# A change to a kernel

A Trainium2 kernel in raw Bass. Each change is traced through the code before it is run; then its result is given, and at the end why.

## The inputs

From the reference program:

~~~python
D_MODEL = 1024
BATCH = 1
SEQ = 256
DEPTH = 2
HEAD_DIM = 64
POOL_WINDOWS = (2, 4, 8, 16)
POOL_GROUPS = 4
POOL_GROUP_DIM = 64
POOL_WIDTH = POOL_GROUPS * POOL_GROUP_DIM
DIFF_HEADS = 4
DIFF_V_DIM = 2 * HEAD_DIM
DIFF_QK_WIDTH = DIFF_HEADS * 2 * HEAD_DIM
DIFF_WIDTH = DIFF_HEADS * DIFF_V_DIM
SB_HEADS = 4
SB_WIDTH = SB_HEADS * HEAD_DIM
FOX_HEADS = 4
FOX_WIDTH = FOX_HEADS * HEAD_DIM
N_BRANCHES = 4
BRANCH_WIDTHS = (POOL_WIDTH, DIFF_WIDTH, SB_WIDTH, FOX_WIDTH)
MIX_WIDTH = POOL_WIDTH + DIFF_WIDTH + SB_WIDTH + FOX_WIDTH
IN_SPLITS = (POOL_WIDTH,
             DIFF_QK_WIDTH, DIFF_QK_WIDTH, DIFF_WIDTH,
             SB_WIDTH, SB_WIDTH, SB_WIDTH,
             FOX_WIDTH, FOX_WIDTH, FOX_WIDTH, FOX_HEADS,
             N_BRANCHES * D_MODEL)
D_IN = sum(IN_SPLITS)
D_FF = -(-(8 * D_MODEL) // (3 * 256)) * 256
Q_BLOCK = 128
ROPE_THETA = 10000.0
NORM_EPS = 1e-6
kernel_name = 'hybrid_gated_parallel_mixers'
_drawn_inputs = setup_inputs
def setup_inputs(seed: int = 0) -> dict:
    key = jax.random.key(seed)
    ks = jax.random.split(key, 22)
    branch_row_scale = jnp.concatenate(
        [jnp.full((w,), w ** -0.5, jnp.float32) for w in BRANCH_WIDTHS])[:, None]
    return {
        'x': _normal(ks[0], (BATCH, SEQ, D_MODEL), 1.0),
        'attn_norm': 1.0 + _normal(ks[1], (DEPTH, D_MODEL), 0.02),
        'ffn_norm': 1.0 + _normal(ks[2], (DEPTH, D_MODEL), 0.02),
        'w_in': _normal(ks[3], (DEPTH, D_MODEL, D_IN), D_MODEL ** -0.5),
        'b_gate': _normal(ks[4], (DEPTH, N_BRANCHES, D_MODEL), 0.1),
        'b_forget': 3.0 + _normal(ks[5], (DEPTH, FOX_HEADS), 0.5),
        'pool_w': _normal(ks[6], (DEPTH, POOL_GROUPS, POOL_GROUP_DIM, POOL_GROUP_DIM), POOL_GROUP_DIM ** -0.5),
        'pool_scale': 1.0 + _normal(ks[7], (DEPTH, POOL_WIDTH), 0.02),
        'diff_q_norm': 1.0 + _normal(ks[8], (DEPTH, HEAD_DIM), 0.02),
        'diff_k_norm': 1.0 + _normal(ks[9], (DEPTH, HEAD_DIM), 0.02),
        'diff_subln': 1.0 + _normal(ks[10], (DEPTH, DIFF_V_DIM), 0.02),
        'lam_q1': _normal(ks[11], (DEPTH, HEAD_DIM), 0.1),
        'lam_k1': _normal(ks[12], (DEPTH, HEAD_DIM), 0.1),
        'lam_q2': _normal(ks[13], (DEPTH, HEAD_DIM), 0.1),
        'lam_k2': _normal(ks[14], (DEPTH, HEAD_DIM), 0.1),
        'fox_q_norm': 1.0 + _normal(ks[15], (DEPTH, HEAD_DIM), 0.02),
        'fox_k_norm': 1.0 + _normal(ks[16], (DEPTH, HEAD_DIM), 0.02),
        'w_branch': _normal(ks[17], (DEPTH, MIX_WIDTH, D_MODEL), 1.0) * branch_row_scale,
        'w_out': _normal(ks[18], (DEPTH, D_MODEL, D_MODEL), D_MODEL ** -0.5),
        'w_ffn_up': _normal(ks[19], (DEPTH, D_MODEL, 2 * D_FF), D_MODEL ** -0.5),
        'w_ffn_down': _normal(ks[20], (DEPTH, D_FF, D_MODEL), D_FF ** -0.5),
    }
def setup_inputs(seed=0):
    import zlib
    import numpy as np
    out = dict(_drawn_inputs(seed))
    spreads = {}
    factors = {'ffn_norm': 3.148,
     'pool_scale': 4.962,
     'diff_q_norm': 5.343,
     'diff_k_norm': 5.142,
     'diff_subln': 5.259,
     'lam_q1': 2.732,
     'lam_q2': 2.81,
     'lam_k2': 2.675,
     'fox_q_norm': 8.0,
     'fox_k_norm': 8.0}
    for name, (base, spread) in spreads.items():
        noise = np.random.default_rng([zlib.crc32(name.encode()), seed]).standard_normal(out[name].shape)
        drawn = base * np.exp(spread * noise) if base else spread * noise
        out[name] = __import__('jax').numpy.asarray(drawn.astype(out[name].dtype))
    for name, factor in factors.items():
        out[name] = (out[name] * factor).astype(out[name].dtype)
    return out
~~~

## The kernel

This version passes the check below. Parts that the changes do not touch are left out, as marked.

~~~python
import math
from contextlib import ExitStack
import numpy as np
import concourse.bass as bass
from concourse import mybir
F32 = mybir.dt.float32
F32R = mybir.dt.float32r
BF16 = mybir.dt.bfloat16
I32 = mybir.dt.int32
ALU = mybir.AluOpType
ACT = mybir.ActivationFunctionType
AX_X = mybir.AxisListType.X
P = 128
TT = 2
SEQ = TT * P
DEPTH = 2
D = 1024
KD = D // P
HD = 64
# ... lines 20 to 72 left out
for _u, (_n, _k) in enumerate(UNITS):
    FIRST.setdefault(ITEMS[_n][0], _u)
LAST = {ITEMS[_n][0]: _u for _u, (_n, _k) in enumerate(UNITS)}
GROUPS = {FIRST["dq"]: 4, LAST[("out", 1)] - 3: 4, FIRST[("ffg", 0)]: 4, U - 4: 4}
# ... lines 77 to 81 left out
AHEAD = 4
# ... lines 83 to 87 left out
JOBS = [("diff", h) for h in range(4)] + [("fox", p) for p in range(2)]
def timetable(*entries):
    table = {}
    for slot, stage, *args in entries:
        table.setdefault(slot, []).append((stage, *args))
    return table
MIXING_PE = [
    (14, "sb_scores", 0), (18, "sb_sums", 0), (20, "sb_out", 0), (20, "sb_scores", 1),
    (23, "sb_sums", 1), (24, "tr_qk", "dk"), (25, "sb_out", 1), (25, "scores", "diff", 0), (30, "tr_probs", "diff", 0),
    (30, "scores", "diff", 1), (30, "pv", "diff", 0), (35, "cum"), (35, "scores", "diff", 2), (35, "tr_probs", "diff", 1),
    (37, "scores", "diff", 3), (37, "pv", "diff", 1), (39, "tr_probs", "diff", 2), (39, "tr_fox", "fq"), (39, "tr_fox", "fk"),
    (39, "pv", "diff", 2), (39, "tr_forget"), (42, "tr_probs", "diff", 3), (42, "scores", "fox", 0), (42, "pv", "diff", 3),
    (47, "tr_probs", "fox", 0), (47, "scores", "fox", 1), (47, "pool_a"), (47, "pv", "fox", 0), (50, "pool_b"),
    (52, "tr_probs", "fox", 1), (54, "tr_diff", 1), (56, "tr_diff", 0), (56, "pv", "fox", 1), (68, "tr_merged", 0),
# ... lines 102 to 110 left out
QK_BANKS = {"dq": "TO", "dk": "AB"}
def stage_parts(stage, *args):
# ... lines 113 to 117 left out
    if stage == "tr_fox":
        return [((stage, args[0]), {"fq": "A", "fk": "B"}[args[0]])]
    if stage in ("cum", "pool_a", "pool_b", "tr_forget"):
        return [((stage,), "T")]
    if stage in ("sb_scores", "sb_sums"):
# ... lines 123 to 126 left out
        kind, h = args
        return [((stage, kind, h), "AB")]
    if stage == "tr_probs":
        return [((stage, *args), "T" if args[0] == "diff" else "TO")]
# ... lines 131 to 135 left out
        return [((stage, args[0], t), ("AB", "TO")[args[0]][t]) for t in range(TT)]
    raise ValueError(stage)
STAGE_EVENTS = [e for e, _ in stage_parts(*PE_NEXT)]
for _u in range(U):
    for _s in PE_TIMETABLE.get(_u, []) + PE_MID.get(_u, []):
        STAGE_EVENTS += [e for e, _ in stage_parts(*_s)]
QUAD = 32
NQUAD = P // QUAD
# ... lines 144 to 174 stand in the diff
    (33, "maxima", "diff", 2), (36, "gate", 1), (37, "softmax", "diff", 2), (37, "maxima", "diff", 3),
    (37, "pv_evac", "diff", 1), (38, "fox_evac", "fk"), (39, "pv_evac", "diff", 2), (39, "fox_evac", "fq"),
    (39, "softmax", "diff", 3), (40, "gate", 2), (41, "maxima", "fox", 0), (41, "softmax", "fox", 0),
    (42, "pv_evac", "diff", 3), (44, "gate", 3), (47, "maxima", "fox", 1), (48, "diff_norm"), (48, "pv_evac", "fox", 0),
    (49, "softmax", "fox", 1), (49, "gate", 4), (49, "pool_evac_b"), (52, "gate", 5), (54, "diff_evac", 1),
    (56, "diff_evac", 0), (56, "gate", 6), (57, "pv_evac", "fox", 1), (60, "gate", 7), (69, "merged_evac", 0),
    (71, "merged_evac", 1)]
def evacuations(mixing, *branches):
# ... lines 183 to 191 left out
    for p in range(NPAIR):
        ffn += [(FIRST[("ffu", p)], "ff_gate", p)]
    ffn += [(FF_DONE[NPAIR], "ff_gate", NPAIR)]
    for p, u in enumerate(FF_DONE):
        ffn += [(u, "ff_up", p), (FF_TURN[p], "act_turn", p), (FF_TURN[p] + 6, "act_evac", p)]
# ... lines 197 to 199 left out
    return sorted(norms + mixing + list(branches) + ffn, key=lambda e: e[0])
# ... lines 201 to 205 left out
def evac_events(order):
    out = []
    for _, *s in order:
        if s[0] == "norm_evac":
            out += [("norm", *s[1:])]
        elif s[0] == "pool_evac_b":
            out += [("pool", 0), ("pool", 1)]
        elif s[0] == "sb_evac":
            out += [("sb", s[1])]
        elif s[0] == "pv_evac" and s[1] == "fox":
            out += [("fox", s[2])]
        elif s[0] == "diff_evac":
            out += [("diff", s[1])]
        elif s[0] == "merged_evac":
            out += [("merged", s[1], t) for t in range(TT)]
        elif s[0] == "act_evac":
            out += [("act", s[1], t) for t in range(TT)]
    return out
def constant_blocks():
    q = np.arange(P)
    key, col = q[:, None], q[None, :]
    blocks = {}
    blocks["ident"] = np.eye(P)
    blocks["causal"] = np.where(col > key, NEG, 0.0)
    blocks["strict_neg"] = np.where(key >= col, NEG, 0.0)
    blocks["minus_upto"] = (key <= col) * -1.0
    blocks["minus_from"] = (key >= col) * -1.0
    blocks["minus_ones"] = -np.ones((P, P))
# ... lines 234 to 238 left out
    ss = np.concatenate([-sin, sin], 1).reshape(TT, P, HD)
    blocks["cos"] = cc.transpose(1, 0, 2).reshape(P, -1)
    blocks["sin"] = ss.transpose(1, 0, 2).reshape(P, -1)
    lam = [0.8 - 0.6 * math.exp(-0.3 * layer) for layer in range(DEPTH)]
    blocks["lam"] = np.tile(np.array(lam), (P, 1))
    blocks["one_minus_lam"] = np.tile(1.0 - np.array(lam), (P, 1))
    src, dst = np.arange(SEQ)[:, None], np.arange(SEQ)[None, :]
    assert REACH >= P + max(POOL_WINDOWS) - 1
    for g, w in enumerate(POOL_WINDOWS):
        band = ((src <= dst) & (src > dst - w)) / np.minimum(dst + 1, w) - (src == dst)
        blocks[f"band0_{g}"] = band[0:P, 0:REACH]
        blocks[f"band1_{g}"] = band[P:, P:]
    return {n: np.ascontiguousarray(b, dtype=np.float32) for n, b in blocks.items()}
def build(nc, x, attn_norm, ffn_norm, w_in, b_gate, w_branch, w_out, w_ffn_up, w_ffn_down, consts, params, turned_x, out):
# ... lines 253 to 259 left out
    with ExitStack() as ctx:
        def sb(name, shape, dt=F32, stack=ctx, align=32):
            return stack.enter_context(nc.sbuf_tensor(name, shape, dt, align_bytes=align))
        event_order, more_in_first = {}, {}
        first_norm = {("norm", "attn", t, b): 4 * (b + 1) for t in range(TT) for b in range(2)}
        def signal(name, events, more=0):
            events = list(events)
            semaphore = ctx.enter_context(nc.semaphore(name))
            event_order[id(semaphore)] = {e: i + 1 for i, e in enumerate(events)}
# ... lines 269 to 271 left out
        def nth(semaphore, layer, event):
            order_in_layer = event_order[id(semaphore)]
            if layer == 0 and event in first_norm:
                return first_norm[event]
            return layer * len(order_in_layer) + order_in_layer[event] + more_in_first[id(semaphore)]
# ... lines 277 to 281 left out
        x_sb = sb("x_sb", [P, TT, D])
        hT = [sb("hT_hi", [P, KD, SEQ], F32R, align=LINE), sb("hT_lo", [P, KD, SEQ], F32R, align=LINE)]
        wide = sb("wide", [P, TT, 4 * D])
# ... lines 285 to 307 left out
        fg = sb("fg", [P, 5, 8])
        mixing = ExitStack()
        oT = [sb("oT_hi", [P, 10, SEQ], F32R, mixing, LINE), sb("oT_lo", [P, 10, SEQ], F32R, mixing, LINE)]
        queries = [sb(f"queries_{part}", [P, 4, SEQ], F32R, mixing, LINE) for part in ("hi", "lo")]
        keys = [sb(f"keys_{part}", [P, 4, SEQ], F32R, mixing) for part in ("hi", "lo")]
        qT = {"dq": queries, "dk": keys, "fq": queries, "fk": keys}
        sT = keys
        sticks = ExitStack()
# ... lines 316 to 325 stand in the diff
                   .rearrange("p h (t f) -> p t h f", t=TT) for i, w in enumerate(("fq", "fk"))}
        forgetsT = {"fq": queries[0][:, 2, :], "fk": keys[0][:, 2, :]}
# ... lines 328 to 336 stand in the diff
        ffn_area.close()
        def scratch(t, n, width=512):
            return wide[:, t, 2048 + n * 512:2048 + n * 512 + width]
        XN, TA, TB, SQ = range(4)
        def xn(which, t):
            at, width = {"dq": (2048, 512), "dk": (0, 512), "fq": (512, 256), "fk": (768, 256), "fox": (512, 512)}[which]
            return wide[:, t, at:at + width]
        pool_u = [v_s[:, t, :] for t in range(TT)]
        pooledT = foxes["fq"][:, :, :]
        first_gain = wide[:, 0, 0:KD]
        first_x = wide[:, 0, KD:KD + KD * SEQ].rearrange("p (k q) -> p k q", k=KD)
        def hn(t):
            return wide[:, t, 0:D]
        gain_row = {"ffn": wide[:, 0, D:2 * D], "attn": wide[:, 1, D:2 * D]}
        def merged(t):
            return wide[:, t, 0:D]
        def ff_tmp(t, p, width):
            return wide[:, t, 2048 + 1024 * (p % 2):2048 + 1024 * (p % 2) + width]
        def quads(words):
            return words.rearrange("p (g t k q) -> p g t k q", g=NQUAD, t=TT, k=4)
# ... lines 357 to 366 stand in the diff
            return part[:, blocks[0]:blocks[1], t * P:(t + 1) * P].rearrange("p k (g q) -> p k g q", g=NQUAD)
        def act_blocks(p):
            return 4 * p, 4 * p + FF_BLOCKS[p]
        def ff_act(t, p, width):
            return wide[:, t, 2560 + 1024 * (p % 2):2560 + 1024 * (p % 2) + width]
        def c(name):
            a, w = ccol[name]
            return con[:, a:a + w]
# ... lines 375 to 403 left out
        squares = signal("squares", [(w, t) for w in ("dq", "dk", "fq", "fk") for t in range(TT)])
        normed = signal("normed", [(w, t) for w in ("dq", "dk", "fox") for t in range(TT)])
        rotated = signal("rotated", [(w, t) for w in ("dq", "dk", "fq", "fk") for t in range(TT)])
# ... lines 407 to 412 left out
        turned = [(w, t) for w in ("dq", "dk") for t in range(TT)] + ["fq", "fk"]
        qkT_ready = signal("qkT_ready", turned)
        forgetsT_ready = signal("forgetsT_ready", ["both"])
        qkT_hi = signal("qkT_hi", turned)
# ... lines 417 to 420 left out
        sb_sp = signal("sb_sp", range(2))
        sb_hi = signal("sb_hi", range(2))
        sb_lo = signal("sb_lo", range(2))
        sb_w = signal("sb_w", range(2))
        v_ready = signal("v_ready", [(v, t) for v in ("sv", "fv", "dv") for t in range(TT)])
# ... lines 426 to 448 left out
        turned_stages = list(TURN_AT) + [("act", p) for p in range(NPAIR + 1)]
        spread_stages = [s for s in turned_stages if s not in BY_DRAM]
        block_turned = signal("block_turned", turned_stages)
        block_spread = signal("block_spread", spread_stages)
        rows_out = signal("rows_out", BY_DRAM)
        rows_back = signal("rows_back", BY_DRAM)
        dram_rows = {stage: nc.dram_tensor(f"rows_{stage}", (NQUAD, QUAD, NQUAD, 2 * D // 8), F32, kind="Internal").ap() for stage in BY_DRAM}
        def wait_spread(engine, layer, stage):
            if stage in BY_DRAM:
# ... lines 458 to 463 stand in the diff
            else:
                engine.wait_ge(unit_done, nth(unit_done, layer, LAST[name]))
        def released_by(name, t):
            return {
                "dq": (normed, ("dq", t)), "pf": (u_ready, t), "dk": (normed, ("dk", t)), "ss": (ss_staged, t),
                "svfq": (squares, ("fq", t)), "fkfv": (squares, ("fk", t)), "dv": (v_ready, ("dv", t)),
                "gate": (gate_ready, (name[1], t)), "branch": (gated, (*name[1:], t)),
                "out": (x_out, (t, name[1])), "down": (x_down, (t, name[1])),
# ... lines 472 to 475 left out
        def _(sp):
            filled = [0] * RAW
            def load_unit(g):
# ... lines 479 to 481 left out
                if g >= RAW:
                    sp.wait_ge(lo_ready, nth(lo_ready, *divmod(g - RAW, U)))
                rows = weights[matrix][layer, k * P:(k + 2) * P, :].rearrange("(k p) n -> p k n", p=P)
                at = 0
                for c0, w in columns:
                    sp.dma_start(raw[:, g % RAW, :, at:at + w], rows[:, :, c0:c0 + w]).then_inc(raw_loaded[g % RAW], 16)
                    at += w
                    filled[g % RAW] += 16
            def load_parameters(layer):
                sp.dma_start(parameters[:, :], params[layer]).then_inc(params_loaded, 16)
            def load_turned_x(e):
                part = slice(KD + e * 2 * SEQ, KD + (e + 1) * 2 * SEQ)
                sp.dma_start(wide[:, 0, part], turned_x[:, part]).then_inc(turned_x_loaded[e], 16)
            def load_x(t):
                sp.dma_start(x_sb[:, t, :], x[0, t * P:(t + 1) * P, :]).then_inc(x_loaded[t], 16)
            sp.dma_start(wide[:, 0, 0:KD + SEQ], turned_x[:, 0:KD + SEQ]).then_inc(first_x_loaded[0], 16)
            sp.dma_start(wide[:, 0, KD + SEQ:KD + 2 * SEQ], turned_x[:, KD + SEQ:KD + 2 * SEQ]).then_inc(first_x_loaded[1], 16)
            load_turned_x(1)
            tiles = w_in[0, 2 * P:4 * P, OFF["dq"]:OFF["dq"] + NC].rearrange("(k p) n -> k p n", p=P)
            sp.dma_start(raw[:, 1, 0, :], tiles[0]).then_inc(first_tile_loaded[1], 16)
            sp.dma_start(raw[:, 1, 1, :], tiles[1]).then_inc(raw_loaded[1], 16)
# ... lines 503 to 509 left out
            sp.wait_ge(fills_ready, 1)
            for layer in range(DEPTH):
                for u in range(U):
                    if u in BIAS_AT:
                        g = BIAS_AT.index(u)
                        if g >= 2:
                            sp.wait_ge(gate_ready, nth(gate_ready, layer, (g - 2, 1)))
                        elif layer:
                            sp.wait_ge(gate_ready, nth(gate_ready, layer - 1, (6 + g, 1)))
                        sp.dma_start(bias[:, g % 2, :], b_gate[layer, g // 2, (g % 2) * NC:(g % 2 + 1) * NC]
                                     .partition_broadcast(P)).then_inc(bias_loaded[g % 2], 16)
                    if u == O0 + 5:
                        sp.wait_ge(summed, nth(summed, layer, (1, 1)))
                        sp.dma_start(gain_row["ffn"], ffn_norm[layer].partition_broadcast(P)) \
                            .then_inc(gain_loaded["ffn"], 16)
                        if layer + 1 < DEPTH:
                            sp.dma_start(gain_row["attn"], attn_norm[layer + 1].partition_broadcast(P)) \
                                .then_inc(gain_loaded["attn"], 16)
                    if layer + 1 < DEPTH and u == F0 + 8:
                        sp.wait_ge(gated, nth(gated, layer, (1, 3, 1)))
                        load_parameters(layer + 1)
                    if layer * U + u + RAW < DEPTH * U:
                        load_unit(layer * U + u + RAW)
# ... lines 533 to 549 stand in the diff
                            sp.dma_start(spread[b * QUAD:(b + 1) * QUAD, a, :, 0:blocks, :],
                                         turned[a * QUAD:(a + 1) * QUAD, b, :, 0:blocks, :]).then_inc(block_spread, 16)
                    if layer == 0:
                        if u == 2:
                            for t in range(TT):
                                load_x(t)
                        if u == 3:
                            sp.dma_start(con[:, 0:first_band], consts[:, 0:first_band]).then_inc(consts_loaded, 16)
                        if u == 14:
                            sp.dma_start(con[:, first_band:ncol], consts[:, first_band:ncol]).then_inc(bands_loaded, 16)
                        if u == 4:
                            load_parameters(0)
            for t, j in ((0, 0), (0, 1), (1, 0)):
                half = slice(j * NC, (j + 1) * NC)
                sp.wait_ge(x_down, nth(x_down, DEPTH - 1, (t, j)))
                sp.dma_start(out[0, t * P:(t + 1) * P, half], x_sb[:, t, half]).then_inc(stored, 16)
            sp.wait_ge(last_sum, 1)
            sp.dma_start(out[0, P:SEQ, D - NC:D - NC // 2], x_sb[:, 1, D - NC:D - NC // 2]).then_inc(stored, 16)
            sp.wait_ge(stored, 16 * 5)
        @block.gpsimd
        def _(pool):
# ... lines 571 to 576 left out
            pool.memset(forgets["fq"][:, :, :, 2:4], 1.0).then_inc(pool_step, 1)
            pool.wait_ge(pool_step, count_step())
            pool.memset(forgets["fk"][:, :, :, 0:2], 1.0).then_inc(fills_ready, 1)
# ... lines 580 to 583 left out
            for layer in range(DEPTH):
# ... lines 585 to 594 left out
                def rotate(which, t):
                    i = ("dq", "dk").index(which)
# ... lines 597 to 608 left out
                def fox_gain(which, t):
                    i = 2 + ("fq", "fk").index(which)
                    pool.wait_ge(normed, nth(normed, layer, ("fox", t)))
                    pool.tensor_tensor(
                        foxes[which][:, t, :].rearrange("p (h d) -> p h d", d=HD), xn(which, t).rearrange("p (h d) -> p h d", d=HD),
                        gains[:, i:i + 1, :].broadcast_to([P, 4, HD]), ALU.mult).then_inc(rotated, 1)
                for which in ("dq", "dk"):
                    for t in range(TT):
                        rotate(which, t)
                for which in ("fq", "fk"):
# ... lines 619 to 621 left out
                for t in range(TT):
                    last = pool.tensor_tensor(scratch(t, TB).rearrange("p (h d) -> p h d", h=4),
                                              o_d[:, t, :, :], o_d[:, t, :, :], ALU.mult)
                last.then_inc(o_sq, 1)
                for j in range(2):
                    for n in range(1, 4):
                        for t in range(TT):
                            pool.wait_ge(gated, nth(gated, layer, (j, n, t)))
                            m = merged(t)[:, j * NC:(j + 1) * NC]
                            ins = pool.tensor_tensor(m, m, wide[:, t, n * D + j * NC:n * D + (j + 1) * NC], ALU.add)
# ... lines 632 to 637 left out
        def _(act):
# ... lines 639 to 681 left out
            def qk_norm(layer, which):
                if which == "dk":
                    act.wait_ge(block_turned, nth(block_turned, layer, "ss"))
                head_squares(layer, which)
            def fox_forget(layer):
# ... lines 687 to 696 left out
            def qk_evac(layer, which):
                if which in TURN_AT:
                    wait_spread(act, layer, which)
                for t in range(TT):
                    if which in TURN_AT:
                        src = spread_columns(which, t, (0, 4))
                    else:
                        act.wait_ge(stage_done, nth(stage_done, layer, ("tr_qk", which, t)))
                        src = bank[QK_BANKS[which][t]].rearrange("p (h g q) -> p h g q", h=4, g=NQUAD)
                    act.activation(by_quads(qT[which][0], (0, 4), t), src, ACT.Copy).then_inc(qkT_hi, 1)
            def pool_evac_a(layer):
                act.wait_ge(stage_done, nth(stage_done, layer, ("pool_a",)))
                act.activation(pooledT, bank["T"].rearrange("p (n q) -> p n q", n=2), ACT.Copy).then_inc(pooled, 1)
            def pool_evac_b(layer):
# ... lines 711 to 713 left out
            def ss(layer):
                act.wait_ge(y_ready["attn"], nth(y_ready["attn"], layer, "y"))
                for t in range(TT):
                    wait_item(act, layer, "ss", t)
                    src = item_bank(layer, ITEM_AT["ss"], t)
# ... lines 719 to 721 left out
            def ss_evac(layer):
                wait_spread(act, layer, "ss")
                for t in range(TT):
                    act.activation(by_quads(sT[0], (0, 4), t), spread_columns("ss", t, (0, 4)), ACT.Copy).then_inc(sT_hi, 1)
            def dv(layer):
                for t in range(TT):
                    wait_item(act, layer, "dv", t)
                    act.activation(v_d[:, t, :], item_bank(layer, ITEM_AT["dv"], t), ACT.Copy, scale=y_attn[:, t:t + 1]) \
                        .then_inc(v_ready, 1)
            def pf(layer):
                for t in range(TT):
                    act.wait_ge(forget_in, nth(forget_in, layer, t))
                    act.activation(pool_u[t], item_bank(layer, ITEM_AT["pf"], t)[:, 0:256], ACT.Copy,
                                   scale=y_attn[:, t:t + 1]).then_inc(u_ready, 1)
            def sb_logs(layer, pair):
# ... lines 737 to 742 left out
            def sb_split(layer, pair):
                act.wait_ge(sb_sp, nth(sb_sp, layer, pair))
                act.activation(softplus[0][:, :, :], sb2[:, :, :], ACT.Copy).then_inc(sb_hi, 1)
            def sb_weights(layer, pair):
                act.wait_ge(stage_done, nth(stage_done, layer, ("sb_sums", pair)))
                act.activation(sb1[:, :, :], bankAB[:, :, 0:384], ACT.Exp).then_inc(sb_w, 1)
            def sb_evac(layer, pair):
                act.wait_ge(stage_done, nth(stage_done, layer, ("sb_out", pair)))
                lhs_part(layer, ("sb", pair), oT[0][:, 6 + pair, :], bank["O"][:, 0:SEQ])
            def svfq(layer):
                act.wait_ge(normed, nth(normed, layer, ("dk", 1)))
                fox_staged(layer, "fq", "svfq", 256, v_s)
            def fkfv(layer):
                fox_staged(layer, "fk", "fkfv", 0, v_f)
            def fox_evac(layer, which):
                act.wait_ge(stage_done, nth(stage_done, layer, ("tr_fox", which)))
                src = bank[{"fq": "A", "fk": "B"}[which]].rearrange("p (h q) -> p h q", h=2)
                act.activation(qT[which][0][:, 0:2, :], src, ACT.Copy).then_inc(qkT_hi, 1)
            def forget_evac(layer):
# ... lines 762 to 767 stand in the diff
                    act.wait_ge(probs_ready, nth(probs_ready, layer, jobs[jobs.index((kind, h)) - 1]))
                for b, m in (("A", 0), ("B", 1)):
                    act.activation(expd[:, m, 0:256], bank[b][:, 0:256], ACT.Exp, bias=nmx[:, m:m + 1],
                                   accum_out=den[:, m:m + 1])
                    last = act.activation(expd[:, m, 256:384], bank[b][:, 256:384], ACT.Exp, bias=nmx[:, 2 + m:3 + m],
                                          accum_out=den[:, 2 + m:3 + m])
                last.then_inc(exped, 1)
            def probs_evac(layer, kind, h):
                act.wait_ge(stage_done, nth(stage_done, layer, ("tr_probs", kind, h)))
                ins = act.activation(probsT[:, 0, :], bank["T"][:, 0:384], ACT.Copy)
                if kind == "fox":
                    ins = act.activation(probsT[:, 1, :], bank["O"][:, 0:384], ACT.Copy)
                ins.then_inc(probsT_ready, 1)
            def pv_evac(layer, kind, h):
                if kind == "fox":
                    act.wait_ge(stage_done, nth(stage_done, layer, ("pv", kind, h)))
                    lhs_part(layer, ("fox", h), oT[0][:, 8 + h, :], bank["O"][:, 0:SEQ])
            def diff_evac(layer, t):
                act.wait_ge(stage_done, nth(stage_done, layer, ("tr_diff", t)))
                lhs_part(layer, ("diff", t), oT[0][:, 2:6, t * P:(t + 1) * P],
                         bank["TO"[t]].rearrange("p (h q) -> p h q", h=4), gsub)
            def sigmoid(layer, n, t):
                act.wait_ge(gate_ready, nth(gate_ready, layer, (2 * n + 1, t)))
                g = wide[:, t, n * D:(n + 1) * D]
                act.activation(g, g, ACT.Sigmoid).then_inc(gate_open, 1)
            def merged_evac(layer, j):
# ... lines 794 to 797 left out
            def ff_gate(layer, p):
# ... lines 799 to 807 left out
            def act_evac(layer, p):
                wait_spread(act, layer, ("act", p))
                for t in range(TT):
                    lhs_part(layer, ("act", p, t), by_quads(aT[0], act_blocks(p), t), spread_columns(("act", p), t, (0, FF_BLOCKS[p])))
            def nothing(*_):
                pass
            stages = dict(residual=nothing, gain=nothing, squares=row_squares, norm_ffn=nothing, norm_evac=norm_evac,
                          qk_norm=qk_norm, lambda_sums=lambda_sums, lambdas=nothing, pf=pf, sb_split=sb_split, maxima=nothing,
                          sb_mask=nothing, fox_norm=nothing,
                          fox_forget=fox_forget, qk_evac=qk_evac, cum_evac=nothing, pool_evac_a=pool_evac_a,
                          pool_evac_b=pool_evac_b, ss=ss, ss_evac=ss_evac, sb_logs=sb_logs, svfq=svfq,
# ... lines 819 to 825 stand in the diff
            act.dma_start(raw[:, 0, 0, :], w_in[0, 0:P, OFF["dq"]:OFF["dq"] + NC]).then_inc(first_tile_loaded[0], 16)
            act.dma_start(raw[:, 0, 1, :], w_in[0, P:2 * P, OFF["dq"]:OFF["dq"] + NC]).then_inc(raw_loaded[0], 16)
            act.preload_act_table_set("natural_log_exp_and_others")
            for u in range(2):
                if u:
                    first_hi(2)
                    first_hi(3)
                act.wait_ge(first_tile_loaded[u], 16)
# ... lines 834 to 837 left out
            for g in range(2, AHEAD):
# ... lines 839 to 841 left out
            for g in range(DEPTH * U):
                layer, u = divmod(g, U)
                for stage, *args in ACT_TIMETABLE.get(u, ()):
# ... lines 845 to 854 left out
                if g + AHEAD < DEPTH * U:
                    split_hi(g + AHEAD)
            act.wait_ge(last_sum, 2)
            act.dma_start(out[0, P:SEQ, D - NC // 2:D], x_sb[:, 1, D - NC // 2:D]).then_inc(stored, 16)
        @block.vector
        def _(vec):
# ... lines 861 to 892 left out
            def mean_square(which, layer, n):
# ... lines 894 to 896 left out
                vec.tensor_scalar(m_[:, n:n + TT], m_[:, n:n + TT], 1.0 / D, EPS, ALU.mult, ALU.add).then_inc(vec_step, 1)
# ... lines 898 to 925 left out
            def head_sums(layer, which):
                for t in range(TT):
                    vec.wait_ge(squares, nth(squares, layer, ("fk" if which == "fox" else which, t)))
# ... lines 929 to 956 left out
            def qk_norm(layer, which):
# ... lines 958 to 960 left out
            def pf_items(layer):
                for t in range(TT):
                    wait_item(vec, layer, "pf", t)
# ... lines 964 to 976 left out
            def fox_forget(layer):
# ... lines 978 to 995 left out
                vec.tensor_scalar(forgets["fk"][:, :, :, 2:4], forgets["fq"][:, :, :, 0:2], -1.0, None, ALU.mult) \
                    .then_inc(forget_out, 1)
            def pool_evac_b(layer):
# ... lines 999 to 1002 left out
            def sb_mask(layer, pair):
# ... lines 1004 to 1006 left out
            def sb_split(layer, pair):
# ... lines 1008 to 1010 left out
            def qk_evac(layer, which):
# ... lines 1012 to 1019 left out
            def fox_evac(layer, which):
# ... lines 1021 to 1024 left out
            def ss_evac(layer):
                for t in range(TT):
                    vec.wait_ge(sT_hi, nth(sT_hi, layer, t))
                    high, low = (by_quads(part, (0, 4), t) for part in sT)
                    vec.tensor_tensor(low, spread_columns("ss", t, (0, 4)), high.bitcast(F32), ALU.subtract).then_inc(sT_ready, 1)
            def sb_evac(layer, pair):
# ... lines 1031 to 1038 left out
            def softmax(layer, kind, h):
# ... lines 1040 to 1059 left out
                        vec.tensor_scalar(probs_of["fox"][i][:, 0:256], expd[:, i, 0:256], r[:, i:i + 1], None, ALU.mult)
                        last = vec.tensor_scalar(probs_of["fox"][i][:, 256:384], expd[:, i, 256:384],
                                                 r[:, 2 + i:3 + i], None, ALU.mult)
                last.then_inc(probs_ready, 1)
            def pv_evac(layer, kind, h):
# ... lines 1065 to 1083 left out
            def diff_evac(layer, t):
                lhs_rest(layer, ("diff", t), oT[1][:, 2:6, t * P:(t + 1) * P],
                         bank["TO"[t]].rearrange("p (h q) -> p h q", h=4), oT[0][:, 2:6, t * P:(t + 1) * P], gsub)
            def gate(layer, g):
                if g == 1:
                    vec.wait_ge(rotated, nth(rotated, layer, ("fk", 1)))
                if g == 2:
                    vec.wait_ge(qkT_ready, nth(qkT_ready, layer, ("dq", 1)))
# ... lines 1092 to 1103 left out
            def merged_evac(layer, j):
# ... lines 1105 to 1108 left out
            def ff_gate(layer, p):
# ... lines 1110 to 1115 left out
            def ff_up(layer, p):
# ... lines 1117 to 1123 left out
            def turn_blocks(layer, stage, ready, event, source):
                vec.wait_ge(ready, nth(ready, layer, event))
                turned, _, blocks = turning(stage)
# ... lines 1127 to 1129 left out
                last.then_inc(block_turned, 1)
            def turn(layer, stage):
# ... lines 1132 to 1136 left out
            def act_turn(layer, p):
                turn_blocks(layer, ("act", p), ff_ready, (p, 1), lambda t: ff_act(t, p, FF_BLOCKS[p] * P))
            def act_evac(layer, p):
# ... lines 1140 to 1142 left out
            def nothing(*_):
                pass
            stages = dict(qk_sums=qk_sums, row_mean=row_mean, residual=residual, gain=gain, squares=nothing, norm_ffn=norm_ffn, norm_evac=norm_evac,
                          qk_norm=qk_norm, lambda_sums=lambda_sums, lambdas=lambdas, pf=pf_items, sb_split=sb_split, maxima=maxima,
                          fox_forget=fox_forget, qk_evac=qk_evac, cum_evac=cum_evac, pool_evac_a=nothing,
                          pool_evac_b=pool_evac_b, ss=nothing, ss_evac=ss_evac, sb_logs=nothing, svfq=nothing,
                          sb_mask=sb_mask, fox_norm=fox_norm,
                          sb_weights=nothing, sb_evac=sb_evac, forget_evac=nothing, fox_evac=fox_evac, fkfv=nothing, dv=nothing,
                          softmax=softmax, probs_evac=nothing, pv_evac=pv_evac, diff_norm=diff_norm,
                          diff_evac=diff_evac, gate=gate, sigmoid=nothing, branch=branch,
                          merged_evac=merged_evac, ff_gate=ff_gate, ff_up=ff_up, turn=turn, act_turn=act_turn, act_evac=act_evac)
# ... lines 1154 to 1199 left out
        def _(pe):
# ... lines 1201 to 1250 left out
            def cum(layer):
                pe.wait_ge(forget_out, nth(forget_out, layer, "softplus"))
                take("T", forget_out, layer, "aug")
                sp = fg[:, 4, :]
# ... lines 1255 to 1291 left out
            def sb_sums(layer, pair):
                pe.wait_ge(sb_lo, nth(sb_lo, layer, pair))
                for i in range(2):
                    b = bank["AB"[i]]
                    for part in softplus:
                        sp = part[:, i, :]
# ... lines 1298 to 1347 left out
            def pv(layer, kind, h):
                pe.wait_ge(probsT_ready, nth(probsT_ready, layer, (kind, h)))
                if kind == "diff":
                    pe.wait_ge(v_ready, nth(v_ready, layer, ("dv", 1)))
# ... lines 1352 to 1537 left out
def kernel(**inputs):
# ... lines 1539 to 1542 left out
    for name in _INS:
        a = np.ascontiguousarray(inputs[name])
        arrays[f"in_{name}_dram"] = a
        args.append(nc.dram_tensor(f"in_{name}_dram", a.shape, mybir.dt.from_np(a.dtype), kind="ExternalInput").ap())
    consts = np.concatenate(list(constant_blocks().values()), axis=1)
    arrays["consts_dram"] = consts
    args.append(nc.dram_tensor("consts_dram", consts.shape, F32, kind="ExternalInput").ap())
    arrays["params_dram"] = parameter_block(inputs)
    args.append(nc.dram_tensor("params_dram", arrays["params_dram"].shape, F32, kind="ExternalInput").ap())
    arrays["turned_x_dram"] = turned_input(inputs)
    args.append(nc.dram_tensor("turned_x_dram", arrays["turned_x_dram"].shape, F32, kind="ExternalInput").ap())
    args.append(nc.dram_tensor("out_dram", (1, SEQ, D), F32, kind="ExternalOutput").ap())
# ... lines 1555 to 1557 left out
~~~

## The check

Each version is built for the chip and then run in the instruction-level simulator with its race detector on. The run must end, and the outputs must be finite and agree with the reference within bounds. A version can fail by a data race, a semaphore race, a deadlock, NaN or inf, wrong values, a read of memory that it has not written, or a refusal by the build. The simulator fills memory that was never written with NaN and refuses most reads of bytes that still belong to an earlier tile.

## Change 1, to the kernel above

~~~diff
--- before.py
+++ after.py
@@ -144,31 +144,31 @@
 FF_BLOCKS = [4] * NPAIR + [2]
 FF_DONE = [FIRST[("ffu", _p)] + 4 for _p in range(NPAIR)] + [LAST["fflast"] + 1]
 FF_TURN = [_u + 1 for _u in FF_DONE[:-1]] + [FF_DONE[-1] + 4]
-TURN_AT = {"ss": 9, "dq": 14}
+TURN_AT = {"ss": 9, "dq": 13}
 SPREAD_AT = {}
 BY_DRAM = ('ss', 'dq')
-for _s in BY_DRAM:
-    for _way in ("out", "back"):
-        SPREAD_AT.setdefault(TURN_AT[_s] + AHEAD, []).append((_s, _way))
+for _s in ('dq',):
+    for _a, _way in enumerate(("out", "back")):
+        SPREAD_AT.setdefault(TURN_AT[_s] + AHEAD + _a, []).append((_s, _way))
 for _p, _u in enumerate(FF_TURN):
     for _a in range(NQUAD):
         SPREAD_AT.setdefault(_u + AHEAD + _a, []).append((("act", _p), _a))
 EARLY = [name for g, size in GROUPS.items() for name, last in LAST.items() if g <= last < g + size]
 MIXING_ACT = [
-    (4, "qk_norm", "dq"), (8, "ss"), (11, "lambda_sums"), (13, "ss_evac"), (14, "qk_norm", "dk"), (14, "sb_logs", 0),
-    (14, "sb_split", 0), (16, "sb_weights", 0), (19, "svfq"), (19, "qk_evac", "dq"), (20, "sb_logs", 1), (21, "sb_split", 1),
-    (21, "sb_evac", 0), (21, "fkfv"), (22, "sb_weights", 1), (24, "qk_evac", "dk"), (25, "sb_evac", 1), (25, "dv"),
-    (27, "softmax", "diff", 0), (29, "probs_evac", "diff", 0), (30, "pf"), (30, "fox_forget"), (32, "softmax", "diff", 1),
-    (36, "softmax", "diff", 2), (37, "probs_evac", "diff", 1), (38, "softmax", "diff", 3), (38, "probs_evac", "diff", 2),
-    (39, "fox_evac", "fq"), (39, "fox_evac", "fk"), (39, "forget_evac"), (41, "probs_evac", "diff", 3),
-    (42, "softmax", "fox", 0), (46, "sigmoid", 0, 0), (46, "probs_evac", "fox", 0), (48, "softmax", "fox", 1),
-    (48, "pool_evac_a"), (48, "sigmoid", 0, 1), (48, "sigmoid", 1, 0), (48, "sigmoid", 1, 1), (48, "pv_evac", "fox", 0),
-    (49, "pool_evac_b"), (52, "probs_evac", "fox", 1), (53, "sigmoid", 2, 1), (53, "sigmoid", 2, 0), (54, "diff_evac", 1),
-    (56, "diff_evac", 0), (56, "pv_evac", "fox", 1), (60, "sigmoid", 3, 0), (61, "sigmoid", 3, 1), (69, "merged_evac", 0),
-    (72, "merged_evac", 1)]
+    (4, "qk_norm", "dq"), (8, "ss"), (10, "rows_out", "ss"), (11, "lambda_sums"), (12, "rows_back", "ss"), (13, "ss_evac"),
+    (14, "qk_norm", "dk"), (14, "sb_logs", 0), (14, "sb_split", 0), (16, "sb_weights", 0), (19, "svfq"), (19, "qk_evac", "dq"),
+    (20, "sb_logs", 1), (21, "sb_split", 1), (21, "sb_evac", 0), (21, "fkfv"), (22, "sb_weights", 1), (24, "qk_evac", "dk"),
+    (25, "sb_evac", 1), (25, "dv"), (27, "softmax", "diff", 0), (29, "probs_evac", "diff", 0), (30, "pf"), (30, "fox_forget"),
+    (32, "softmax", "diff", 1), (36, "softmax", "diff", 2), (37, "probs_evac", "diff", 1), (38, "softmax", "diff", 3),
+    (38, "probs_evac", "diff", 2), (39, "fox_evac", "fq"), (39, "fox_evac", "fk"), (39, "forget_evac"),
+    (41, "probs_evac", "diff", 3), (42, "softmax", "fox", 0), (46, "sigmoid", 0, 0), (46, "probs_evac", "fox", 0),
+    (48, "softmax", "fox", 1), (48, "pool_evac_a"), (48, "sigmoid", 0, 1), (48, "sigmoid", 1, 0), (48, "sigmoid", 1, 1),
+    (48, "pv_evac", "fox", 0), (49, "pool_evac_b"), (52, "probs_evac", "fox", 1), (53, "sigmoid", 2, 1), (53, "sigmoid", 2, 0),
+    (54, "diff_evac", 1), (56, "diff_evac", 0), (56, "pv_evac", "fox", 1), (60, "sigmoid", 3, 0), (61, "sigmoid", 3, 1),
+    (69, "merged_evac", 0), (72, "merged_evac", 1)]
 MIXING_DVE = [
     (3, "qk_sums", "dq"), (5, "row_mean"), (5, "qk_norm", "dq"), (7, "lambda_sums"), (9, "turn", "ss"), (10, "lambdas"),
-    (13, "ss_evac"), (14, "qk_norm", "dk"), (14, "sb_mask", 0), (14, "sb_split", 0), (14, "turn", "dq"), (19, "sb_mask", 1),
+    (13, "ss_evac"), (13, "turn", "dq"), (14, "qk_norm", "dk"), (14, "sb_mask", 0), (14, "sb_split", 0), (19, "sb_mask", 1),
     (19, "qk_evac", "dq"), (20, "sb_split", 1), (22, "sb_evac", 0), (24, "qk_evac", "dk"), (25, "sb_evac", 1),
     (25, "maxima", "diff", 0), (27, "softmax", "diff", 0), (29, "pf"), (29, "fox_norm"), (29, "fox_forget"),
     (30, "maxima", "diff", 1), (30, "pv_evac", "diff", 0), (32, "softmax", "diff", 1), (32, "gate", 0), (32, "cum_evac"),
@@ -316,10 +316,10 @@
         softplus = [sb(f"softplus_{part}", [P, 2, 384], F32R, sticks) for part in ("hi", "lo")]
         sticks.close()
         v_d = sb("v_d", [P, TT, 512], F32, mixing)
+        foxes = {w: sb(f"{w}_gained", [P, TT, 256], F32, mixing) for w in ("fq", "fk")}
         o_d = sb("o_d", [P, TT, 4, P], F32, mixing)
         v_s = sb("v_s", [P, TT, 256], F32, mixing)
         v_f = sb("v_f", [P, TT, 256], F32, mixing)
-        foxes = {w: sb(f"{w}_gained", [P, TT, 256], F32, mixing) for w in ("fq", "fk")}
         forget_rows = sb("forget_rows", [P, P + 16], F32, mixing)
         forget_window = {(w, t): forget_rows[:, 8 * i + 4 * t:8 * i + 4 * t + P] for i, w in enumerate(("fq", "fk")) for t in range(TT)}
         forgets = {w: forget_rows[:, 8 * i:8 * i + P].rearrange("p (h r) -> p h r", h=4)[:, :, 0:8]
@@ -328,9 +328,10 @@
         sb1 = sb("sb1", [P, 2, 384], F32, mixing)
         sb2 = sb("sb2", [P, 2, 384], F32, mixing)
         expd = sb2
-        probs_diff = sb("probs_diff", [P, 384], F32, mixing)
+        probs_room = sb("probs_room", [P, 1152], F32, mixing)
+        probs_diff = probs_room[:, 0:384]
         probs_of = {"diff": [probs_diff[:, :]], "fox": [sb1[:, 0, :], sb1[:, 1, :]]}
-        probsT = sb("probsT", [P, 2, 384], F32, mixing)
+        probsT = probs_room[:, 384:1152].rearrange("p (i q) -> p i q", i=2)
         mixing.close()
         ffn_area = ExitStack()
         aT = [sb("aT_hi", [P, KF, SEQ], F32R, ffn_area, LINE), sb("aT_lo", [P, KF, SEQ], F32R, ffn_area, LINE)]
@@ -357,10 +358,11 @@
         early = (quads(wide[:, 0, D:2 * D]), quads(wide[:, 1, D:2 * D]))
         late = (quads(v_d[:, :, :].rearrange("p t d -> p (t d)")), quads(o_d[:, :, :, :].rearrange("p t h d -> p (t h d)")))
         normed_place = (quads(wide[:, 0, 0:D]), quads(wide[:, 1, 0:D]))
+        unused = (quads(o_d[:, :, :, :].rearrange("p t h d -> p (t h d)")), quads(probs_room[:, 0:D]))
         def turning(stage):
             kind = stage if isinstance(stage, str) else stage[0]
             blocks = FF_BLOCKS[stage[1]] if kind == "act" else 4
-            return (*{"act": normed_place, "diff": late}.get(kind, early), blocks)
+            return (*{"act": normed_place, "dq": unused, "dk": unused, "diff": late}.get(kind, early), blocks)
         def spread_columns(stage, t, blocks):
             return turning(stage)[1][:, :, t, blocks[0]:blocks[1], :].rearrange("p g k q -> p k g q")
         def by_quads(part, blocks, t):
@@ -458,6 +460,17 @@
                 engine.wait_ge(rows_back, 16 * NQUAD * nth(rows_back, layer, stage))
             else:
                 engine.wait_ge(block_spread, 16 * NQUAD * NQUAD * nth(block_spread, layer, stage))
+        def rows_to_dram(engine, layer, stage):
+            if layer:
+                wait_spread(engine, layer - 1, stage)
+            engine.wait_ge(block_turned, nth(block_turned, layer, stage))
+            engine.dma_start(dram_rows[stage].rearrange("a r b x -> (a r) b x"),
+                             turning(stage)[0].rearrange("p b t k q -> p b (t k q)")).then_inc(rows_out, 16)
+        def rows_from_dram(engine, layer, stage):
+            engine.wait_ge(rows_out, 16 * nth(rows_out, layer, stage))
+            for b in range(NQUAD):
+                engine.dma_start(turning(stage)[1][b * QUAD:(b + 1) * QUAD, :, :, :, :].rearrange("p a t k q -> p a (t k q)"),
+                                 dram_rows[stage][:, :, b, :].rearrange("a r x -> r a x")).then_inc(rows_back, 16)
         def wait_item(engine, layer, name, t):
             if t == 0 and name in EARLY:
                 engine.wait_ge(early_done, nth(early_done, layer, name))
@@ -533,17 +546,10 @@
                     for stage, a in SPREAD_AT.get(u, ()):
                         turned, spread, blocks = turning(stage)
                         if a == "out":
-                            if layer:
-                                wait_spread(sp, layer - 1, stage)
-                            sp.wait_ge(block_turned, nth(block_turned, layer, stage))
-                            sp.dma_start(dram_rows[stage].rearrange("a r b x -> (a r) b x"),
-                                         turned.rearrange("p b t k q -> p b (t k q)")).then_inc(rows_out, 16)
+                            rows_to_dram(sp, layer, stage)
                             continue
                         if a == "back":
-                            sp.wait_ge(rows_out, 16 * nth(rows_out, layer, stage))
-                            for b in range(NQUAD):
-                                sp.dma_start(spread[b * QUAD:(b + 1) * QUAD, :, :, :, :].rearrange("p a t k q -> p a (t k q)"),
-                                             dram_rows[stage][:, :, b, :].rearrange("a r x -> r a x")).then_inc(rows_back, 16)
+                            rows_from_dram(sp, layer, stage)
                             continue
                         sp.wait_ge(block_turned, nth(block_turned, layer, stage))
                         for b in range(NQUAD):
@@ -762,6 +768,10 @@
                 act.wait_ge(stage_done, nth(stage_done, layer, ("tr_forget",)))
                 act.activation(forgetsT["fq"], bank["T"][:, 0:SEQ], ACT.Copy)
                 act.activation(forgetsT["fk"], bank["T"][:, SEQ:2 * SEQ], ACT.Copy).then_inc(forgetsT_ready, 1)
+            def rows_out_stage(layer, stage):
+                rows_to_dram(act, layer, stage)
+            def rows_back_stage(layer, stage):
+                rows_from_dram(act, layer, stage)
             def softmax(layer, kind, h):
                 act.wait_ge(maxed, nth(maxed, layer, (kind, h)))
                 if (kind, h) != jobs[0]:
@@ -819,7 +829,7 @@
                           sb_weights=sb_weights, sb_evac=sb_evac, forget_evac=forget_evac, fox_evac=fox_evac, fkfv=fkfv, dv=dv,
                           softmax=softmax, probs_evac=probs_evac, pv_evac=pv_evac, diff_norm=nothing,
                           diff_evac=diff_evac, gate=nothing, sigmoid=sigmoid, branch=nothing,
-                          merged_evac=merged_evac, ff_gate=ff_gate, ff_up=nothing, turn=nothing, act_turn=nothing, act_evac=act_evac)
+                          merged_evac=merged_evac, ff_gate=ff_gate, ff_up=nothing, rows_out=rows_out_stage, rows_back=rows_back_stage, turn=nothing, act_turn=nothing, act_evac=act_evac)
             def first_hi(k):
                 act.wait_ge(turned_x_loaded[k // 2], 16)
                 act.activation(hT[0][:, k, :], first_x[:, k, :], ACT.Copy, scale=first_gain[:, k:k + 1]).then_inc(lhs_hi, 1)
~~~

### Trace

**Step 1. Hunks in order.**
- Timetable: `TURN_AT["dq"]` goes 14 to 13. `SPREAD_AT` holds dq only, "out" at 17 and "back" at 18. ACT gains `rows_out` ss at 10 and `rows_back` ss at 12. DVE moves `turn` dq to 13, after `ss_evac`.
- Allocation: `foxes` moves ahead of `o_d`.
- `probs_room` of 1152 words replaces `probs_diff` and `probsT`, which become views of it.
- `turning("dq")` now gives `unused`: turned in `o_d`, spread in `probs_room[:, 0:1024]`.
- Helpers `rows_to_dram` and `rows_from_dram`, using `rows_out`, `rows_back`, `block_turned` and `dram_rows`.
- SP calls the helpers, now for dq only.
- ACT gets two stage functions and two entries in its `stages` dict.

**Step 2. Where the buffers land.** Offsets from the start of `mixing`: oT 2 x 10240 = 20480, queries to 28672, keys to 36864. `softplus` is 2 x 3072, covering 36864–43008, and is then closed, so `v_d` covers 36864–40960. Old: o_d to 45056, v_s 47104, v_f 49152, foxes 53248. New: foxes 40960–45056, o_d 45056–49152, v_s to 51200, v_f to 53248. Everything after is unchanged, and 1536 + 3072 = 4608 = 1152 words, so the total does not grow. `aT` is 2 x 22 x 1024 = 45056, so it covers 0–45056. The new `o_d` therefore overlaps neither `softplus` nor `aT`; `foxes` takes over those overlaps. These offsets assume no padding from `LINE`, whose value is left out; both areas open with a `LINE`-aligned buffer.

**Step 3. Can `foxes` be written while `softplus` is still read?** Foxes at 40960–43008 lies over the tail of `softplus_lo`, read last by PE in `sb_sums` pair 1 (slot 23). The writer is `fox_gain` on GpSimd, after `pool.wait_ge(normed, ... ("fox", t))`. That comes from DVE `fox_norm` at slot 29. DVE has by then run `sb_evac` 1 at slot 25; its counterpart on ACT waits `stage_done` of `("sb_out", 1)`, which follows `sb_sums` 1 in PE order. The DVE body of `sb_evac` is left out, but it forms the remainder from ACT's high part. The chain orders the write after the read.

**Step 4. Foxes against `aT_lo`.** Words 40960–45056 are blocks 18 to 21 of `aT_lo`. In layer 0 the last fox readers are `tr_fox` (39) and, through `pooledT`, `pool_b` (50). The writes of those blocks are FFN evacuations, whose input products PE makes much later. In layer 1 `softplus` and then `fox_gain` follow layer 1 products, after PE's layer 0 down products. No overlap in time is visible.

**Step 5. Does `turn` dq overwrite a live `o_d`?** Layer 0, slot 13: `o_d` has had no user. Layer 1: the layer 0 readers include GpSimd (`o_sq`) and PE in `tr_diff`. ACT `diff_evac` waits `tr_diff`, and DVE takes its high part, so DVE is ordered after PE. GpSimd's reads precede its merged adds, on which the next layer depends. In the other direction, DVE `pv_evac` diff 0 writes `o_d` at slot 30. The DMA that reads `o_d` raises `rows_out`; SP waits 32 before `rows_back`; ACT `qk_evac` at 19 waits `rows_back` >= 16 x 4 x 2 = 128; it raises `qkT_hi`, which DVE's `qk_evac` needs before subtracting. The DMA read is over before slot 30.

**Step 6. Does the spread collide in `probs_room`?** The four DMAs fill words 0:1024 on all 128 partitions, so all of `probs_diff` and words 0:640 of `probsT`. Readers: ACT and DVE `qk_evac` dq at 19. DVE writes `probs_diff` in `softmax` diff 0 (27), after its own read and after ACT's through `qkT_hi`. ACT writes `probsT` at 29 after `tr_probs`, which needs DVE's probabilities. Layer 1's DMA waits on layer 1's `block_turned` dq, far after PE's `pv` fox 1. Words 1024:1152 are not read by the spread: `quads(probs_room[:, 0:D])` has 4 x 2 x 4 x 32 = 1024 words. Ordered both ways.

**Step 7. Shared semaphores with two issuers.** `rows_out` and `rows_back` count ss and dq together, now raised from ACT's queue and SP's. The skill's DMA page warns that two DMAs in flight on one semaphore can satisfy a count early. Targets of `rows_out`: 16, 32, 48, 64; of `rows_back`: 64, 128, 192, 256. Can dq's 16 arrive before ss's? SP's dq copy waits `block_turned` dq, raised in DVE slot 13. There the list has `(13, "ss_evac"), (13, "turn", "dq")`, and the sort is stable by slot. DVE `ss_evac` waits `sT_hi`, raised by ACT after `wait_spread(act, layer, "ss")`, so all 64 of ss's back increments, and before them its 16 out increments, are in. Layer 1's ss copy on ACT follows its own layer 0 `qk_evac` wait for 128. Only one stage is in flight at a time. Four back copies share one semaphore, but the wait is for their full sum.

**Step 8. `block_turned` order and stale waits.** Its events run ss, dq, act 0..; DVE raises them at 9, 13, later. The numbers agree. `rows_to_dram` in layer 1 waits for layer 0's `rows_back` before overwriting `dram_rows`.

**Step 9. Deadlock?** ACT at slot 10 waits DVE slot 9 `turn` ss, which needs ACT slot 8 `ss`; ACT has by then split units up to 13. ACT at 12 waits its own DMA, and at 13 its own four. SP at u = 17 first waits `lo_ready` for unit 17, split around DVE slot 13; dq's turn there needs GpSimd `rotate`, fed by DVE slot 5. SP at 18 issues the back copies, wanted by ACT at 19, with AHEAD = 4 in hand. No cycle closes. The body of DVE `turn` is left out.

**Step 10. ss on ACT: did it lose an SP wait?** The ss copies still use `early`. The out copy waits `block_turned` ss; the back copy writes `wide[:, 1, D:2D]`. Its earlier users there are the gates and branches and `gain_row["attn"]`, an operand of the layer-end norm. DVE reaches slot 9 after that norm, whose results fed PE's layer 1 products; the norm's own lines are left out. In layer 0 the first x loads stay in `wide[:, 0]`, and ACT's reads of them precede its own `ss`. `gate` 2 still waits `qkT_ready` dq.

**Step 11. Legality and names.** `act.dma_start` is an HWDGE issue, which the skill allows from ACT. Partitions come from dim 0 in each SBUF side (`p b (t k q)`, and a 32-row slice). `probsT[:, 0, :]` and `probs_diff[:, :]` index views as before. `rows_out` and `rows_back` are keys in ACT's dict only, and appear only in `MIXING_ACT`. `dk` in `turning` is never reached, since `TURN_AT` lacks it.

**Step 12. Weighing.** No fault came out. The riskiest new access is the dq spread into `probs_room` with its count on semaphores shared by two queues; it is closed by `(13, "ss_evac")` standing ahead of `(13, "turn", "dq")` together with `wait_spread(act, layer, "ss")`. What remains open is the left-out bodies of `turn`, `rotate` and the norm. The forecast is that the version will pass.

Verdict before the run: it passes the check (chance of passing: 86 in 100).

### Result

The version passed the check.

## Why change 1 passed

A near version failed with a data race:

~~~text
RaceCondition: Single-core race (core 0)
WRITE(softplus_hi) without proper synchronization with prior op READ(v_d) that updates rows_out to 32, but this WRITE only waited on rows_out >= 16. The prior op is SDMA packets on HWDGE queue of SP (qSPDynamicHW) engines 0,1,2,3,4,5,6,7,8,9,10,11,12,13,14,15 (#34 on engine 0).
Prior Instruction I-106 :  SP DMACopy wait:S[block_turned]>=2 out=[dt.float32@rows_dq_set:[[1024, 128], [1, 1024]]] in=[dt.float32@v_d_set:[[1024, 128], [1, 1024]]] queue=qSPDynamicHW mode=Copy oob_is_err=True cce_op=AluOpType.bypass single_packet=False ant_dge_precooked=True  update:S[rows_out]+=16
[cut]
~~~

From that version to this one:

~~~diff
--- before.py
+++ after.py
@@ -317,8 +317,8 @@
         sticks.close()
         v_d = sb("v_d", [P, TT, 512], F32, mixing)
+        foxes = {w: sb(f"{w}_gained", [P, TT, 256], F32, mixing) for w in ("fq", "fk")}
         o_d = sb("o_d", [P, TT, 4, P], F32, mixing)
         v_s = sb("v_s", [P, TT, 256], F32, mixing)
         v_f = sb("v_f", [P, TT, 256], F32, mixing)
-        foxes = {w: sb(f"{w}_gained", [P, TT, 256], F32, mixing) for w in ("fq", "fk")}
         forget_rows = sb("forget_rows", [P, P + 16], F32, mixing)
         forget_window = {(w, t): forget_rows[:, 8 * i + 4 * t:8 * i + 4 * t + P] for i, w in enumerate(("fq", "fk")) for t in range(TT)}
@@ -329,7 +329,8 @@
         sb2 = sb("sb2", [P, 2, 384], F32, mixing)
         expd = sb2
-        probs_diff = sb("probs_diff", [P, 384], F32, mixing)
+        probs_room = sb("probs_room", [P, 1152], F32, mixing)
+        probs_diff = probs_room[:, 0:384]
         probs_of = {"diff": [probs_diff[:, :]], "fox": [sb1[:, 0, :], sb1[:, 1, :]]}
-        probsT = sb("probsT", [P, 2, 384], F32, mixing)
+        probsT = probs_room[:, 384:1152].rearrange("p (i q) -> p i q", i=2)
         mixing.close()
         ffn_area = ExitStack()
@@ -358,8 +359,9 @@
         late = (quads(v_d[:, :, :].rearrange("p t d -> p (t d)")), quads(o_d[:, :, :, :].rearrange("p t h d -> p (t h d)")))
         normed_place = (quads(wide[:, 0, 0:D]), quads(wide[:, 1, 0:D]))
+        unused = (quads(o_d[:, :, :, :].rearrange("p t h d -> p (t h d)")), quads(probs_room[:, 0:D]))
         def turning(stage):
             kind = stage if isinstance(stage, str) else stage[0]
             blocks = FF_BLOCKS[stage[1]] if kind == "act" else 4
-            return (*{"act": normed_place, "dq": late, "diff": late}.get(kind, early), blocks)
+            return (*{"act": normed_place, "dq": unused, "dk": unused, "diff": late}.get(kind, early), blocks)
         def spread_columns(stage, t, blocks):
             return turning(stage)[1][:, :, t, blocks[0]:blocks[1], :].rearrange("p g k q -> p k g q")
~~~

The place that could most easily break is the new staging area of dq. Its turned blocks are read by the SP DMA that raises `rows_out` to 32, and nothing makes ACT wait for that count before its first `softplus` writes: ACT issues `(14, "sb_split", 0)` before `(19, "qk_evac", "dq")`, the stage that waits for dq's rows.

In the near version `turning("dq")` gave `late`, whose first place is `v_d`. `v_d` is the first buffer allocated after `sticks.close()`, so it lies on the bytes of `softplus`. The message names this: WRITE(softplus_hi) waited only on `rows_out >= 16`, while I-106, the SP copy out of `v_d`, raises it to 32.

Here `unused` puts the turned blocks in `o_d`, and `foxes` now stands between `v_d` and `o_d`. With `softplus` 6144 bytes, `v_d` 4096 and `foxes` 4096 per partition, `o_d` begins 8192 bytes after the start of `softplus`, beyond its end. The spread goes to `probs_room`, also beyond it. The early write then touches no byte of the transfer. Later writers of `o_d` and `probs_room` come after `qk_evac` dq, which waits `rows_back`, itself behind `rows_out` 32. The rule is the race detector's and the DMA page's: a wait for the completion count orders a DMA's read against a later write.

On a chip. No chip run of this version is shown, and a pass in the simulator leaves that open.

The trace in hindsight. The forecast was right. Step 2 decided it: "The new `o_d` therefore overlaps neither `softplus` nor `aT`". Recounted, the offsets stand: `softplus` 36864–43008, `foxes` 40960–45056, `o_d` 45056–49152. Steps 5 and 6 then order the later writers through `rows_back` >= 128. Step 12 ranks the shared semaphore counts as the riskiest access, but the near run shows that the overlap with `softplus` is the closer danger, and it names a semaphore value only as the missing wait. No step's conclusion is false, but two statements are loose: step 4 writes "Words 40960–45056" for what are byte offsets, and step 1's "`SPREAD_AT` holds dq only" leaves out the `("act", _p)` entries that the next loop still adds. Steps 3, 5, 9 and 10 rested partly on left-out bodies, and step 2 on unprinted `LINE` padding; the pass settles these for the simulator only.

To carry over. When a DMA's staging area moves into a buffer that shares bytes with a closed allocation, lay out the byte ranges in allocation order. Then check each engine's writes to the overlapping names against the completion count it has actually waited for.
